# A change to a kernel

A Trainium2 kernel in Tile. Each change is traced through the code before it is run; then its result is given, and at the end why.

## The inputs

From the reference program:

~~~python
D_MODEL = 1024
BATCH = 1
SEQ = 2048
DEPTH = 1
GLA_HEADS = 4
GLA_DV = 96
GLA_DK = 48
GLA_QK = GLA_HEADS * GLA_DK
GLA_WIDTH = GLA_HEADS * GLA_DV
GLA_RANK = 16
GLA_TAU = 16.0
GLA_CHUNK = 64
DSA_HEADS = 4
DSA_HEAD_DIM = 64
DSA_WIDTH = DSA_HEADS * DSA_HEAD_DIM
DSA_IDX_HEADS = 8
DSA_IDX_DIM = 32
DSA_TOPK = 256
DSA_QBLOCK = 128
S5_GROUPS = 24
S5_GROUP_CH = 16
S5_STATE = 64
S5_WIDTH = S5_GROUPS * S5_GROUP_CH
D_MIX = GLA_WIDTH + DSA_WIDTH + S5_WIDTH
IN_SIZES = (GLA_QK, GLA_QK, GLA_WIDTH, GLA_RANK, GLA_WIDTH,
            DSA_WIDTH, DSA_WIDTH, DSA_WIDTH, DSA_IDX_HEADS * DSA_IDX_DIM, DSA_IDX_DIM, DSA_IDX_HEADS,
            S5_WIDTH)
D_IN = 2616
MOE_GROUPS = 4
MOE_EXPERTS_PER_GROUP = 8
MOE_EXPERTS = MOE_GROUPS * MOE_EXPERTS_PER_GROUP
MOE_TOPK = 2
MOE_HIDDEN = 512
MOE_BLOCK = 128
RMS_EPS = 1e-6
kernel_name = 'hybrid_gla_dsa_s5_hier_moe_block'
~~~

The reference program's inputs, by name, type and shape:

~~~text
x: float32 [1, 2048, 1024]
c: float32 [1, 1024]
ada_w: float32 [1, 1024, 6144]
ada_b: float32 [1, 6144]
norm1_g: float32 [1, 1024]
w_in: float32 [1, 1024, 2616]
gla_gate_w: float32 [1, 16, 192]
gla_gate_b: float32 [1, 192]
gla_norm_g: float32 [1, 96]
dsa_norm_g: float32 [1, 256]
s5_a_re: float32 [1, 24, 64]
s5_a_im: float32 [1, 24, 64]
s5_log_step: float32 [1, 24]
s5_b_re: float32 [1, 24, 64, 16]
s5_b_im: float32 [1, 24, 64, 16]
s5_c_re: float32 [1, 24, 16, 64]
s5_c_im: float32 [1, 24, 16, 64]
s5_d: float32 [1, 24, 16]
s5_glu_w: float32 [1, 384, 384]
s5_glu_b: float32 [1, 384]
s5_norm_g: float32 [1, 384]
w_out: float32 [1, 1024, 1024]
norm2_g: float32 [1, 1024]
router_grp_w: float32 [1, 1024, 4]
router_grp_b: float32 [1, 4]
router_exp_w: float32 [1, 1024, 32]
router_exp_b: float32 [1, 32]
exp_w_gate: float32 [1, 32, 1024, 512]
exp_w_up: float32 [1, 32, 1024, 512]
exp_w_down: float32 [1, 32, 512, 1024]
final_norm_g: float32 [1024]
~~~

## The kernel

This version passes the check below. Parts that the changes do not touch are left out, as marked.

~~~python
import math
from statistics import NormalDist
from contextlib import ExitStack
import concourse.bass as bass
import concourse.tile as tile
from concourse import mybir
F32 = mybir.dt.float32
F32R = mybir.dt.float32r
BF = mybir.dt.bfloat16
I32 = mybir.dt.int32
U32 = mybir.dt.uint32
AF = mybir.ActivationFunctionType
OP = mybir.AluOpType
AX = mybir.AxisListType.X
PSUM = bass.MemoryType.PSUM
DRAM = bass.MemoryType.DRAM
P = 128
T = 2048
D = 1024
KD = D // P
# ... lines 21 to 25 left out
GQ, GK, GV, GLR, GR = 0, 192, 384, 768, 784
DQ, DK_, DV_ = 1168, 1424, 1680
IQ, IK, IW, SU = 1936, 2192, 2224, 2232
# ... lines 29 to 31 left out
def body(tc, x, c, ada_w, ada_b, norm1_g, w_in, gla_gate_w, gla_gate_b, gla_norm_g, dsa_norm_g,
# ... lines 33 to 38 left out
    V, S, G, TE = nc.vector, nc.scalar, nc.gpsimd, nc.tensor
    con = es.enter_context(tc.tile_pool(name="con", bufs=1))
    dr = es.enter_context(tc.tile_pool(name="dr", bufs=1, space=DRAM))
    def rsqrt_(pool, ms, n, tag, rows=P):
        sh = pool.tile([P, n], I32, name="rs_i", tag=tag + "_i")
        y_ = pool.tile([P, n], F32, name="rs_y", tag=tag + "_y")
        t_ = pool.tile([P, n], F32, name="rs_t", tag=tag + "_t")
        sh, y, t, ms = sh[:rows], y_[:rows], t_[:rows], ms[:rows]
        V.tensor_scalar(sh, ms.bitcast(I32), 1, None, op0=OP.logical_shift_right)
        V.tensor_scalar(y.bitcast(I32), sh, -1, 0x5F3759DF, op0=OP.mult, op1=OP.add)
        for _ in range(3):
            V.tensor_mul(t, y, y)
            V.tensor_mul(t, t, ms)
            V.tensor_scalar(t, t, -0.5, 1.5, op0=OP.mult, op1=OP.add)
            V.tensor_mul(y, y, t)
        return y_
    jmp = con.tile([P, P], I32, name="jmp")
    G.iota(jmp, pattern=[[1, P]], base=0, channel_multiplier=-1)
    ident = con.tile([P, P], F32, name="ident")
    V.tensor_scalar(ident, jmp, 0.0, None, op0=OP.is_equal)
    ones = con.tile([P, P], F32, name="ones")
    V.memset(ones, 1.0)
    mod_d = dr.tile([6, D], F32, name="mod_d")
    modc = con.tile([P, 2, KD], F32, name="modc")
    mdx = ExitStack()
    mp = mdx.enter_context(tc.tile_pool(name="mod", bufs=1))
    mw = mdx.enter_context(tc.tile_pool(name="modw", bufs=6))
    mps = mdx.enter_context(tc.tile_pool(name="modp", bufs=1, space=PSUM))
    cc = mp.tile([P, KD], F32, name="cc")
    with nc.allow_non_contiguous_dma(reason="1024 numbers"):
        nc.sync.dma_start(cc, c[0].rearrange("(k p) -> p k", p=P))
    th = mp.tile([P, KD], F32, name="th")
    S.activation(th, cc, AF.Tanh, scale=0.5)
    V.scalar_tensor_tensor(cc, th, 1.0, cc, op0=OP.add, op1=OP.mult)
    sc = mp.tile([P, KD], F32, name="sc")
    V.tensor_scalar(sc, cc, 0.5, None, op0=OP.mult)
    aw = ada_w[0].rearrange("(k p) f -> p k f", p=P)
# ... lines 76 to 86 stand in the diff
        V.scalar_tensor_tensor(row, pr, 1.0 if q // 2 in (1, 4) else 0.0, ab, op0=OP.add, op1=OP.add)
        nc.sync.dma_start(mod_d[q // 2:q // 2 + 1, (q % 2) * 512:(q % 2) * 512 + 512], row)
        if q < 4:
            pcol = mps.tile([P, 4], F32, name="pcol", tag="pr", bufs=1, padded_shape=[P, 512])
            for m in range(4):
                TE.matmul(pcol[:, m:m + 1], row[:, m * P:(m + 1) * P], ones[0:1, 0:1], start=True, stop=True)
            V.tensor_copy(modc[:, q // 2, (q % 2) * 4:(q % 2) * 4 + 4], pcol)
    for q in range(4):
        modulate(q)
    g1c = con.tile([P, KD], F32, name="g1c")
    with nc.allow_non_contiguous_dma(reason="1024 numbers"):
        nc.sync.dma_start(g1c, norm1_g[0].rearrange("(k p) -> p k", p=P))
    gain = con.tile([P, KD], F32, name="gain")
    V.tensor_mul(gain, modc[:, 1], g1c)
    C1 = 256
    hT_d = dr.tile([KD, P, T], F32, name="hT_d")
    u_d = dr.tile([T, 384], F32, name="u_d")
    v_d = dr.tile([T, 384], F32, name="v_d")
    r_d = dr.tile([T, 384], F32, name="r_d")
    dv_d = dr.tile([T, 256], F32, name="dv_d")
    gqk_d = dr.tile([4, P, T], F32, name="gqk_d")
    dqk_d = dr.tile([4, P, T], F32, name="dqk_d")
    lr_d = dr.tile([16, T], F32, name="lr_d")
    mask_d = dr.tile([NB, P, T], BF, name="mask_d")
    score_d = dr.tile([NB, P, T], F32, name="score_d")
    wsrc = w_in[0].rearrange("(k p) f -> p k f", p=P)
    def split(dst_hi, dst_lo, src):
        S.activation(dst_hi, src, AF.Copy)
        V.tensor_sub(dst_lo, src, dst_hi.bitcast(F32))
    def mm3(ps, st, mv, k, last, first=0):
# ... lines 117 to 139 stand in the diff
            mm3(ps[:, :N], (xh(k), xl(k)), (w2[0][:, k, :N], w2[1][:, k, :N]), k, KD - 1)
        ot = pool.tile([P, 512], F32, name="ot", bufs=2)
        off = 0
        for _, n, dst, c0 in job:
            o, p_ = ot[:, off:off + n], ps[:, off:off + n]
            if dst is r_d:
                S.activation(o, p_, AF.Tanh, scale=0.5)
                V.scalar_tensor_tensor(o, o, 1.0, p_, op0=OP.add, op1=OP.mult)
            else:
                S.activation(o, p_, AF.Copy)
            nc.sync.dma_start(dst[b * P:(b + 1) * P, c0:c0 + n], o)
            off += n
    fail = con.tile([P, NB], F32, name="fail")
    V.memset(fail, 0.0)
    caus = con.tile([P, P], F32, name="caus")
    V.tensor_scalar(caus, jmp, 0.0, -BIG, op0=OP.is_gt, op1=OP.mult)
    iota8 = con.tile([P, 8], F32, name="iota8")
    G.iota(iota8, pattern=[[1, 8]], base=0, channel_multiplier=0, allow_small_or_imprecise_dtypes=True)
    smu = con.tile([P, NB], F32, name="smu")
    ssq = con.tile([P, NB], F32, name="ssq")
    p1x = ExitStack()
    ts_ = p1x.enter_context(tc.tile_pool(name="ts", bufs=1, side="right"))
    s1c = p1x.enter_context(tc.tile_pool(name="s1c", bufs=1, side="right"))
    s1 = p1x.enter_context(tc.tile_pool(name="s1", bufs=2, side="right"))
    s1p = p1x.enter_context(tc.tile_pool(name="s1p", bufs=1, space=PSUM, side="right"))
    eps = ts_.tile([P, T], F32, name="eps")
    G.iota(eps, pattern=[[1, T]], base=0, channel_multiplier=0, allow_small_or_imprecise_dtypes=True)
    G.tensor_scalar(eps, eps, -2.0 ** -100, 0.0, op0=OP.mult, op1=OP.add)
# ... lines 168 to 185 stand in the diff
        V.tensor_add(sb[:, nk - P:nk], sb[:, nk - P:nk], caus)
        nc.sync.dma_start(score_d[b, :, :nk], sb[:, :nk])
    sel = s1c.tile([P, 2, 4, 4, 32], F32R, name="sel")
    zs = s1.tile([P, 2, 4, 4, 32], F32, name="zs", tag="ht")
    V.memset(zs, 0.0)
    for h in range(4):
        for j in range(4):
            V.tensor_copy(zs[:, j // 2, h, j], ident[:, h * 32:(h + 1) * 32])
    V.tensor_copy(sel, zs)
    sel = sel.rearrange("p j h r c -> p j h (r c)")
    selk = s1c.tile([64, P], F32R, name="selk")
    for j in range(2):
        V.tensor_copy(selk[:, j * 64:(j + 1) * 64], ident[0:64, 0:64])
    wi = [s1c.tile([P, KD, 328], F32R, name=f"wi{j}") for j in range(2)]
    wst = s1.tile([P, KD, 72], F32, name="wst", bufs=1)
    G.memset(wst, 0.0)
    nc.sync.dma_start(wst[:, :, 0:32], wsrc[:, :, IK:IK + 32])
    with nc.allow_non_contiguous_dma(reason="narrow columns"):
# ... lines 204 to 210 stand in the diff
        t0 = ch * C1
        xs = []
        ss = s1.tile([P, 2], F32, name="ss")
        jk = s1.tile([P, D], BF, name="jk", bufs=1)
        for i in range(2):
            xi = s1.tile([P, D], F32, name="xi", bufs=3)
            nc.sync.dma_start(xi, x[0, t0 + i * P:t0 + (i + 1) * P])
            S.activation(jk, xi, AF.Square, accum_out=ss[:, i:i + 1])
            xs.append(xi)
        V.tensor_scalar(ss, ss, 1.0 / D, EPS, op0=OP.mult, op1=OP.add)
        rs = rsqrt_(s1, ss, 2, "rs1")
        for i in range(2):
            G.tensor_scalar(xs[i], xs[i], rs[:, i:i + 1], 0.0, op0=OP.mult, op1=OP.add)
        xh = s1.tile([P, KD, C1], F32R, name="xh")
        xl = s1.tile([P, KD, C1], F32R, name="xl", bufs=1)
        for k0 in range(0, KD, 4):
            ht = s1.tile([P, KD * P], F32, name="ht", tag="ht").rearrange("p (k c) -> p k c", c=C1)
            for k in range(k0, k0 + 4):
                pt = s1p.tile([P, 2, C1], F32, name="pt", tag="pt", bufs=2)[:, 0]
                for i in range(2):
                    TE.transpose(pt[:, i * P:(i + 1) * P], xs[i][:, k * P:(k + 1) * P], ident)
                S.activation(ht[:, k - k0], pt, AF.Identity, scale=gain[:, k:k + 1], bias=modc[:, 0, k:k + 1])
            V.tensor_copy(xh[:, k0:k0 + 4], ht)
            G.tensor_sub(xl[:, k0:k0 + 4], ht, xh[:, k0:k0 + 4].bitcast(F32))
            nc.sync.dma_start(hT_d[k0:k0 + 4, :, t0:t0 + C1].rearrange("k p t -> p k t"), ht)
        iqs = ts_.tile([P, 8, C1], F32R, name="iqs", bufs=2)
        for m in (2, 0, 1):
            M = P if m < 2 else 72
            pp = s1p.tile([P, C1], F32, name="pp", bufs=1)
            for k in range(KD):
                mm3(pp[:M], [w[:, k, m * P:m * P + M] for w in wi], (xh[:, k], xl[:, k]), k, KD - 1)
            if m < 2:
                qh = s1.tile([P, 2, C1], F32R, name="qh", bufs=1)
                split(qh[:, 0], qh[:, 1], pp)
                for h in range(0, 4, 2):
                    pq = s1p.tile([P, 2, C1], F32, name="pq", tag="pt", bufs=2)
# ... lines 247 to 249 left out
                    if h:
                        S.activation(iqs[:, m * 4 + h:m * 4 + h + 2], pq, AF.Copy)
                    else:
                        V.tensor_copy(iqs[:, m * 4 + h:m * 4 + h + 2], pq)
            else:
                kh = s1.tile([P, C1], F32R, name="kh", bufs=1)
                split(kh[0:32], kh[32:64], pp[0:32])
                pq = s1p.tile([P, 2, C1], F32, name="pq", tag="pt", bufs=2)[:, 0]
                TE.matmul(pq, selk, kh[0:64], start=True, stop=True)
                V.tensor_copy(iks[:, t0:t0 + C1], pq)
                lr = s1.tile([16, C1], F32, name="lr", bufs=1)
                S.activation(lr, pp[32:48], AF.Copy)
                nc.sync.dma_start(lr_d[:, t0:t0 + C1], lr)
                iw = s1.tile([8, C1], F32, name="iw", bufs=1)
                V.tensor_copy(iw, pp[64:72])
                pw = s1p.tile([P, 2, C1], F32, name="pw", tag="pt", bufs=2)[:, :, 0:8]
                for i in range(2):
                    TE.transpose(pw[:, i], iw[:, i * P:(i + 1) * P], ident[0:8, 0:8])
                S.activation(iwa[:, ch * 2:ch * 2 + 2], pw, AF.Abs, scale=1.0 / 16.0)
                S.activation(iws[:, ch * 2:ch * 2 + 2], pw, AF.Sign)
        for i in range(2):
            if ch * 2 + i >= 2:
                scores(ch * 2 + i, iqs, i)
        for i in range(2):
            cs = slice(i * P, (i + 1) * P)
            tok_block(TOK[0], ch * 2 + i, lambda k: xh[:, k, cs], lambda k: xl[:, k, cs], wj, s1,
                      s1p.tile([P, 512], F32, name="pj", bufs=1))
# ... lines 277 to 281 left out
    mdx.close()
# ... lines 283 to 291 left out
    with tc.tile_pool(name="gg", bufs=1, side="right") as gg, \
            tc.tile_pool(name="ggp", bufs=2, space=PSUM, side="right") as ggp:
# ... lines 294 to 316 left out
        S.activation(ta, ta, AF.Exp, scale=-1.0)
        S.activation(ta, ta, AF.Ln, bias=1.0)
# ... lines 319 to 328 left out
    PI = math.pi
    scx = ExitStack()
    sc_ = scx.enter_context(tc.tile_pool(name="s5c", bufs=1))
    shf = sc_.tile([P, LC, P], F32, name="shf")
    with tc.tile_pool(name="s5a", bufs=1, side="right") as s5, \
            tc.tile_pool(name="s5ap", bufs=1, space=PSUM, side="right") as s5p:
# ... lines 335 to 341 left out
        def exp_(o, v, shape):
            n_, r_, w_ = [s5.tile(shape, F32, name=f"ex{j}", tag=f"ex{j}_{shape[1]}", bufs=1) for j in range(3)]
            e_ = s5.tile(shape, I32, name="exi", tag=f"exi_{shape[1]}", bufs=1)
# ... lines 345 to 361 left out
        V.tensor_scalar(x1, ar, dt, None, op0=OP.mult)
        V.tensor_scalar(x2, ai, dt, None, op0=OP.mult)
        def sincos(ang, mul):
# ... lines 365 to 373 left out
            S.activation(co, z, AF.Sin, scale=0.5)
# ... lines 375 to 395 left out
        V.tensor_scalar(t1, x1, float(LC), None, op0=OP.mult)
# ... lines 397 to 441 left out
        for j, X in enumerate((X0, X1)):
# ... lines 443 to 456 left out
        def bc(v, n=GC):
            return v[:, :, None].to_broadcast([P, v.shape[1], n])
# ... lines 459 to 469 left out
            V.tensor_scalar(shf[:, i], jmp, -float((LC - 1 - i) * GC), None, op0=OP.is_equal)
    NE, TW = 32, 8
    tab_d = dr.tile([NE * T, TW], F32, name="tab_d")
    h2_d = dr.tile([T + 1, D], F32, name="h2_d")
    yp_d = dr.tile([T + 1, D], F32, name="yp_d")
    iota32 = con.tile([P, NE], F32, name="iota32")
    G.iota(iota32, pattern=[[1, NE]], base=0, channel_multiplier=0, allow_small_or_imprecise_dtypes=True)
    tokc = con.tile([P, NB], F32, name="tokc")
    G.iota(tokc, pattern=[[P, NB]], base=0, channel_multiplier=1, allow_small_or_imprecise_dtypes=True)
    with tc.tile_pool(name="ini", bufs=1, side="right") as ini:
        t0_ = ini.tile([P, NE * T // P, TW], F32, name="t0_")
        G.memset(t0_, 0.0)
        G.memset(t0_[:, :, 0:1], float(T))
        tab0 = nc.sync.dma_start(tab_d.rearrange("(p n) w -> p n w", p=P), t0_)
        z0 = ini.tile([1, D], F32, name="z0")
        G.memset(z0, 0.0)
        nc.sync.dma_start(h2_d[T:T + 1], z0)
        nc.sync.dma_start(yp_d[T:T + 1], z0)
# ... lines 488 to 512 stand in the diff
            for k0 in range(0, KD, 4):
                xr = fp.tile([P, 4, C1], F32, name="xr", tag="xr", bufs=4)
                nc.sync.dma_start(xr, hT_d[k0:k0 + 4, :, t0:t0 + C1].rearrange("k p t -> p k t"))
                for j in range(2):
                    xx[j].append(fp.tile([P, 4, C1], F32R, name=f"xx{j}", bufs=3))
                S.activation(xx[0][-1], xr, AF.Copy)
                G.tensor_sub(xx[1][-1], xr, xx[0][-1].bitcast(F32))
            if feat:
                ft = fp.tile([P, 4, C1], F32, name="ft", tag="xr", bufs=4)
                for m in range(4):
                    pp = fpp.tile([P, C1], F32, name="pp", bufs=2)
                    for k in range(KD):
                        mm3(pp, [w[:, k, m * P:(m + 1) * P] for w in w2],
                            (xx[0][k // 4][:, k % 4], xx[1][k // 4][:, k % 4]), k, KD - 1)
                    S.activation(ft[:, m], pp, AF.Copy)
                nc.sync.dma_start(job[1][:, :, t0:t0 + C1].rearrange("m p t -> p m t"), ft)
            else:
                for i in range(2):
                    cs = slice(i * P, (i + 1) * P)
                    tok_block(job, ch * 2 + i, lambda k: xx[0][k // 4][:, k % 4, cs],
                              lambda k: xx[1][k // 4][:, k % 4, cs], w2, fp,
                              fpp.tile([P, 512], F32, name="pj", bufs=2))
    tkx = ExitStack()
    tk = tkx.enter_context(tc.tile_pool(name="tk", bufs=1, side="right"))
    scr_len = [7 * P, 26 * P, 42 * P, 58 * P]
    def select(g):
# ... lines 539 to 552 left out
        for n, b in enumerate(blks):
# ... lines 554 to 569 left out
        V.scalar_tensor_tensor(hb, sd, 7.0, mu, op0=OP.mult, op1=OP.add)
# ... lines 571 to 577 left out
        for it in range(NIT):
            V.tensor_scalar(nt, t, -1.0, None, op0=OP.mult)
            na = n_b // 2
            for n, b in enumerate(blks):
                nk = (b + 1) * P
                if n < na:
                    j1 = tk.tile([P, T], BF, name="j1", bufs=1)
                    S.activation(j1[:, :nk], scr_ap(b), AF.Sign, bias=nt[:, n:n + 1], accum_out=cnt[:, n:n + 1])
                else:
                    j2 = tk.tile([P, T], BF, name="j2", bufs=1)
                    V.tensor_scalar(j2[:, :nk], scr_ap(b), t[:, n:n + 1], None,
# ... lines 589 to 619 left out
        for n, b in enumerate(blks):
            nk = (b + 1) * P
            pen = tk.tile([P, T], F32, name="pen", bufs=1)
            V.tensor_scalar(pen[:, :nk], scr_ap(b), lo[:, n:n + 1], None, op0=OP.is_lt, op1=OP.add,
                            accum_out=cnt[:, n:n + 1])
            V.scalar_tensor_tensor(pen[:, :nk], pen[:, :nk], -4.0 * BIG, scr_ap(b), op0=OP.mult, op1=OP.subtract)
            wn, fn = w[:, n:n + 1], f[:, n:n + 1]
            V.tensor_scalar(wn, cnt[:, n:n + 1], -1.0, float(nk - TOPK), op0=OP.mult, op1=OP.add)
            V.tensor_scalar(fn, wn, -1.0, None, op0=OP.add)
            top = tk.tile([P, 8], F32, name="top", bufs=2)
            V.max(top, pen[:, :nk])
# ... lines 631 to 635 left out
        V.tensor_tensor(up, ntau, pv, op=OP.is_equal)
        V.scalar_tensor_tensor(up, w, 0.5, up, op0=OP.is_gt, op1=OP.mult)
        for n, b in enumerate(blks):
# ... lines 639 to 641 left out
        for n, b in enumerate(blks):
            nk = (b + 1) * P
            mk = tk.tile([P, T], BF, name="mk", bufs=3)
            V.tensor_scalar(mk[:, :nk], scr_ap(b), ntau[:, n:n + 1], -BIG, op0=OP.is_lt, op1=OP.mult)
            nc.sync.dma_start(mask_d[b, :, :nk], mk[:, :nk])
    J0, J1, J2, J3 = TOK[1], (GQ, gqk_d), TOK[2], (DQ, dqk_d)
# ... lines 648 to 667 left out
    with tc.tile_pool(name="fb", bufs=1) as fb, tc.tile_pool(name="fbp", bufs=1, space=PSUM) as fbp:
        pf = fbp.tile([P, NB], F32, name="pf")
        TE.matmul(pf, ones, fail, start=True, stop=True)
# ... lines 671 to 676 left out
        with tc.For_i(0, nf, 1):
            for b in range(2, NB):
                nk = (b + 1) * P
                _, (fv,) = nc.values_load_multi_w_load_instructions(fi[0:1, b:b + 1], min_val=0, max_val=1)
                with tc.If(fv > 0):
                    sa = fb.tile([P, T], F32, name="sa")
                    sb_ = fb.tile([P, T], F32, name="sb_")
                    nc.sync.dma_start(sa[:, :nk], score_d[b, :, :nk])
                    cur, oth = sa, sb_
                    for _r in range(TOPK // 8):
                        t8 = fb.tile([P, 8], F32, name="t8")
                        V.max(t8, cur[:, :nk])
                        V.match_replace(out=oth[:, :nk], in_to_replace=t8, in_values=cur[:, :nk], imm_value=-3.0e38)
                        cur, oth = oth, cur
                    mk = fb.tile([P, T], BF, name="mkf")
                    V.tensor_scalar(mk[:, :nk], cur[:, :nk], -2.0e38, -BIG, op0=OP.is_gt, op1=OP.mult)
                    nc.sync.dma_start(mask_d[b, :, :nk], mk[:, :nk])
# ... lines 694 to 696 left out
    con2 = es.enter_context(tc.tile_pool(name="con2", bufs=1, side="right"))
# ... lines 698 to 702 left out
    V.tensor_scalar(tri, jmp, 0.0, None, op0=OP.is_gt)
    s5x = ExitStack()
    s5p = s5x.enter_context(tc.tile_pool(name="s5p", bufs=1, space=PSUM))
    with tc.tile_pool(name="s5", bufs=2) as s5:
        ud = u_d.rearrange("(h n i) c -> n h i c", h=2, i=LC)
        yd = y_d.rearrange("(h n i) c -> n h i c", h=2, i=LC)
        for gb in range(NG // GB):
# ... lines 710 to 712 left out
            for h in range(2):
                u0 = s5.tile([P, LC, GB * GC], F32, name="u0", bufs=1)
                nc.sync.dma_start(u0, ud[:, h, :, gc])
                S.activation(un[:, h].rearrange("p g j c -> p j g c"),
                             u0.rearrange("p j (g c) -> p j g c", g=GB), AF.Copy)
            va, vb, za, zb = [s5.tile([P, GB, LC, GC], F32, name=f"{n_}", bufs=1 if n_ < "w" else 2)
                              for n_ in ("va", "vb", "za", "zb")]
            for k in range(LC):
                for dst, f0, s0, f1, s1_, sub, slot, pw_ in (
                        (va, B0, 1, B1, 1, False, LC - 1 - k, k), (vb, B0, 1, B1, -1, True, LC - 1 - k, k),
                        (za, X0, 1, X1, -1, True, k, k + 1), (zb, X1, 1, X0, 1, False, k, k + 1)):
                    E_ = G if dst is va or dst is vb else V
                    t4 = s5.tile([P, GB, GC], F32, name="t4g" if E_ is G else "t4v")
                    pr_, pi_ = pa[:, pw_, gs], pb[:, pw_, gs]
                    if dst is vb:
                        pr_, pi_ = pi_, pr_
                    E_.tensor_mul(dst[:, :, slot], f0[:, gs], bc(pr_))
                    E_.tensor_mul(t4, f1[:, gs], bc(pi_))
                    (E_.tensor_sub if sub else E_.tensor_add)(dst[:, :, slot], dst[:, :, slot], t4)
# ... lines 732 to 746 left out
            for g in range(GB):
# ... lines 748 to 750 left out
                S.activation(win[:, g], pt, AF.Copy)
# ... lines 752 to 759 left out
            for i in range(LC):
                pm = s5p.tile([P, GB, GC], F32, name="pm", tag="a", bufs=4)
                TE.matmul(pm, shf[:, i], kt, start=True, stop=True)
                S.activation(mk_[:, :, i], pm, AF.Copy)
            yo = s5.tile([P, 2, LC, GB * GC], F32, name="yo", bufs=1)
            NS_ = 3
            for g0 in range(0, GB, NS_):
                ut, xa, xb, gt = [s5.tile([P, NS_, NCK], F32, name=z) for z in ("ut", "xa", "xb", "gt")]
                p1 = s5.tile([P, 2, NS_, NCK], F32, name="p1")
                ss_ = slice(g0, g0 + NS_)
                for n in range(NS_):
                    pu = s5p.tile([P, NCK], F32, name="pu", tag="a", bufs=4)
                    for h in range(2):
                        TE.transpose(pu[:, h * P:(h + 1) * P], un[:, h, g0 + n].rearrange("p j c -> p (j c)"), ident)
                    S.activation(ut[:, n], pu, AF.Copy)
                for n in range(NS_):
                    px = s5p.tile([P, 2, NCK], F32, name="px", tag="a", bufs=4)
                    for j in range(2):
                        TE.matmul(px[:, j], win[:, g0 + n, j], ut[:, n], start=True, stop=True)
                    V.tensor_mul(xa[:, n], px[:, 0], ct[:, g0 + n])
                    V.tensor_mul(xb[:, n], px[:, 1], st[:, g0 + n])
                G.tensor_add(xa, xa, xb)
                for n in range(NS_):
                    gg = gb * GB + g0 + n
# ... lines 784 to 789 left out
                for n in range(NS_):
                    g = g0 + n
                    py = s5p.tile([P, 2, P], F32, name="py", tag="a", bufs=4)
# ... lines 793 to 800 left out
                    S.activation(yo[:, :, :, g * GC:(g + 1) * GC], py.rearrange("p h (i c) -> p h i c", i=LC), AF.Copy)
# ... lines 802 to 811 left out
    dc = dcx.enter_context(tc.tile_pool(name="dc", bufs=1))
    dst = dsx.enter_context(tc.tile_pool(name="dst", bufs=1))
# ... lines 814 to 823 left out
    with tc.tile_pool(name="glc", bufs=1) as glc, tc.tile_pool(name="gl", bufs=2) as gl, \
            tc.tile_pool(name="glp", bufs=1, space=PSUM) as glp:
# ... lines 826 to 832 left out
        for q4 in range(NB // 4):
# ... lines 834 to 837 left out
            for i in range(4):
# ... lines 839 to 841 left out
                S.activation(sq, sq, AF.Tanh, scale=math.sqrt(2.0 / math.pi) * 0.044715)
# ... lines 843 to 847 left out
                S.activation(yt, pt, AF.Copy)
# ... lines 849 to 852 left out
                S.activation(sq, sq, AF.Tanh, scale=0.5)
# ... lines 854 to 860 left out
            for k in range(3):
# ... lines 862 to 864 left out
                S.activation(mt[:, :, k], pt.rearrange("p (b t) -> p b t", b=4), AF.Copy, scale=ngc[:, k:k + 1])
            nc.sync.dma_start(mixT_d[q4 * 4:q4 * 4 + 4, :, 3:6].rearrange("b p k t -> p b k t"), mt)
    with tc.tile_pool(name="gac", bufs=1, side="right") as gac, tc.tile_pool(name="ga", bufs=2, side="right") as ga, \
            tc.tile_pool(name="gap", bufs=1, space=PSUM, side="right") as gap:
# ... lines 869 to 873 left out
        V.tensor_scalar(gcol, gcol, 0.5, None, op0=OP.mult)
        am = gac.tile([P, P], F32, name="am")
        V.tensor_scalar(am, jmp, 0.0, None, op0=OP.is_ge)
# ... lines 877 to 881 left out
        def gla_prep(ch):
            t0 = ch * C1
            o = Ctx()
            o.gq = ga.tile([P, 4, C1], F32, name="gq")
            nc.sync.dma_start(o.gq, gqk_d[:, :, t0:t0 + C1].rearrange("m p t -> p m t"))
            o.enb = ga.tile([P, 2, C1], F32, name="enb")
            nc.sync.dma_start(o.enb, bc_d[:, :, t0:t0 + C1].rearrange("m p t -> p m t"))
            o.vt = ga.tile([P, 2, 384], F32, name="vt")
            nc.sync.dma_start(o.vt, v_d[t0:t0 + C1].rearrange("(b p) c -> p b c", p=P))
            o.rt = ga.tile([P, 2, 384], F32, name="rt")
            nc.sync.dma_start(o.rt, r_d[t0:t0 + C1].rearrange("(b p) c -> p b c", p=P))
            o.eb, o.kd = [ga.tile([P, 2, C1], F32, name=n_) for n_ in ("eb", "kd")]
            S.activation(o.eb, o.enb, AF.Exp, scale=1.0 / 16.0)
            S.activation(o.enb, o.enb, AF.Exp, scale=-1.0 / 16.0)
# ... lines 896 to 903 left out
        def gla_block(o, i):
# ... lines 905 to 909 left out
            S.activation(kt, pt, AF.Copy)
# ... lines 911 to 939 left out
        def gla_tail(o, ch):
            t0 = ch * C1
# ... lines 942 to 948 left out
            for k in range(3):
                pt = gap.tile([P, C1], F32, name="ptk", tag="a", bufs=2)
                for i in range(2):
                    TE.transpose(pt[:, i * P:(i + 1) * P], o.rt[:, i, k * P:(k + 1) * P], ident)
                S.activation(mt[:, :, k], pt.rearrange("p (b t) -> p b t", b=2), AF.Copy, scale=gcol[:, k:k + 1])
            nc.sync.dma_start(mixT_d[ch * 2:ch * 2 + 2, :, 0:3].rearrange("b p k t -> p b k t"), mt)
        NC_ = T // C1
# ... lines 956 to 964 left out
    for ch in range(NCH):
        cs = slice(ch * CH, (ch + 1) * CH)
        for p_ in range(2):
            kd = dst.tile([P, 2, CH], F32, name="kd", bufs=1)
# ... lines 969 to 971 left out
            S.activation(KH[:, p_ * 2:p_ * 2 + 2, cs], kd, AF.Copy)
# ... lines 973 to 975 left out
        vr = dst.tile([P, 4, HS, 64], F32, name="vr", bufs=1)
        nc.sync.dma_start(vr, dv_d[cs].rearrange("(b p) (h d) -> p b h d", p=P, h=HS))
        bs = slice(ch * 4, ch * 4 + 4)
        for b in range(4):
            S.activation(vv[:, ch * 4 + b, :, 0], vr[:, b], AF.Copy)
# ... lines 981 to 989 left out
    def route(b0, n, pps):
        pool = con2
        bs = slice(b0, b0 + n)
        def rt(shape, nm, d=F32):
            return pool.tile([P, RB] + shape, d, name=nm, tag="r_" + nm, bufs=1)[:, 0:n]
# ... lines 995 to 1000 left out
        gm, gp, gi, w1, w2, d1, e1, e2, q1, q2 = [sm(z) for z in
                                                  ("gm", "gp", "gi", "w1", "w2", "d1", "e1", "e2", "q1", "q2")]
        t4, o4 = rt([4], "t4"), rt([4], "o4")
        V.tensor_reduce(gm, g4, op=OP.max, axis=AX)
        V.tensor_sub(t4, g4, bc(gm, 4))
        V.tensor_scalar(o4, t4, 0.0, None, op0=OP.is_equal)
        S.activation(t4, t4, AF.Exp)
        V.tensor_reduce(gp, t4, op=OP.add, axis=AX)
# ... lines 1009 to 1011 left out
        V.tensor_reduce(gi, o4, op=OP.min, axis=AX)
        V.tensor_scalar(gi, gi, 9.0, None, op0=OP.add)
# ... lines 1014 to 1026 left out
        V.tensor_scalar(w1, d1, 1.0, None, op0=OP.add)
        V.reciprocal(w1, w1)
        V.tensor_mul(w1, w1, gp)
        V.tensor_mul(w2, w1, d1)
        O1, O2, pre = rt([NE], "O1"), rt([NE], "O2"), rt([NE], "pre")
        i32b = iota32[:, None, :].to_broadcast([P, n, NE])
        V.tensor_tensor(O1, i32b, bc(e1, NE), op=OP.is_equal)
        V.tensor_tensor(O2, i32b, bc(e2, NE), op=OP.is_equal)
# ... lines 1035 to 1039 left out
        TE.matmul(pq, tri, M2, start=True, stop=False)
        TE.matmul(pq, ones, cum[:, 0:n], start=False, stop=True)
        V.tensor_copy(cum[:, 0], cum[:, n])
        V.tensor_mul(pre, pq, O1)
        V.tensor_reduce(q1, pre, op=OP.add, axis=AX)
        V.tensor_mul(pre, pq, O2)
        V.tensor_reduce(q2, pre, op=OP.add, axis=AX)
        for s_, (ea, eb_, qa, qb, wa) in enumerate(((e1, e2, q1, q2, w1), (e2, e1, q2, q1, w2))):
# ... lines 1048 to 1055 left out
            for i in range(n):
# ... lines 1057 to 1061 left out
                scat.append(st)
    wox = ExitStack()
    wop = wox.enter_context(tc.tile_pool(name="wop", bufs=1, side="right"))
    wor = []
    for k in (0, 1, 2, 5, 6, 7, 3, 4):
        wor.append(wop.tile([P, D], F32, name=f"wor{k}"))
        nc.sync.dma_start(wor[-1], w_out[0, k * P:(k + 1) * P])
    with tc.tile_pool(name="da", bufs=2) as da, tc.tile_pool(name="dp", bufs=1, space=PSUM) as dp:
        for b0 in range(0, NB, 2):
            nks = [(b0 + 1) * P, (b0 + 2) * P]
            qs, mks = [], []
            for i in range(2):
# ... lines 1074 to 1080 left out
                mks.append(mk)
# ... lines 1082 to 1088 left out
                S.activation(qh, qd, AF.Copy)
                for e in range(2):
                    h_, l_ = slice(e * 64, (e + 1) * 64), slice((1 - e) * 64, (2 - e) * 64)
                    S.activation(Q[h_, e], qd[h_, e], AF.Copy)
                    G.tensor_sub(Q[l_, e], qd[l_, e], qh[l_, e].bitcast(F32))
                qs.append(Q)
            sm = da.tile([P, 2, HS], F32, name="sm")
            pf = dp.tile([P, 2, HS, 64], F32, name="pf", bufs=1)
            for h in range(HS):
# ... lines 1098 to 1100 left out
                for i in range(2):
                    nk = nks[i]
                    pr = da.tile([P, T], F32, name="pr", bufs=4)
                    mx = da.tile([P, 4], F32, name="mx", bufs=4)
                    for n, s0 in enumerate(range(0, nk, 512)):
                        sl = min(512, nk - s0)
                        ps = dp.tile([P, 512], F32, name="ps", bufs=3)
                        TE.matmul(ps[:, :sl], qs[i][:, e, p_], KH[:, h, s0:s0 + sl], start=True, stop=False)
                        TE.matmul(ps[:, :sl], qs[i][hs, e, p_], KL[hs, p_, s0:s0 + sl], start=False, stop=True)
                        V.tensor_tensor_reduce(out=pr[:, s0:s0 + sl], in0=ps[:, :sl], in1=mks[i][:, s0:s0 + sl],
                                               op0=OP.add, op1=OP.max, scale=1.0, scalar=-3.0e38,
                                               accum_out=mx[:, n:n + 1])
                    nn = (nk + 511) // 512
# ... lines 1114 to 1116 left out
                    S.activation(pr[:, :nk], pr[:, :nk], AF.Exp, bias=mx[:, 0:1], scale=0.125,
                                 accum_out=sm[:, i, h:h + 1])
                    prs.append(pr)
                po = dp.tile([P, 2, P], F32, name="po", bufs=1)
                for k0 in range(0, b0 + 2, 2):
                    kn = 2
                    pt = dp.tile([P, 2, 2, P], F32, name="pt", bufs=3)
                    for k in range(kn):
                        for i in range(2):
                            if k0 + k <= b0 + i:
                                TE.transpose(pt[:, k, i], prs[i][:, (k0 + k) * P:(k0 + k + 1) * P], ident)
                    ph = da.tile([P, 2, 2, P], F32R, name="ph", bufs=3)
                    pl = da.tile([P, 2, 2, P], F32R, name="pl", bufs=3)
                    if k0 == b0:
                        for k in range(2):
                            S.activation(ph[:, k, k:], pt[:, k, k:], AF.Copy)
                            V.tensor_sub(pl[:, k, k:], pt[:, k, k:], ph[:, k, k:].bitcast(F32))
                    else:
                        S.activation(ph, pt, AF.Copy)
                        V.tensor_sub(pl, pt, ph.bitcast(F32))
                    for k in range(kn):
                        kt = k0 + k
# ... lines 1139 to 1144 left out
                S.activation(oT, po, AF.Copy)
# ... lines 1146 to 1148 left out
            on = da.tile([P, 2, HS, 64], F32, name="on")
# ... lines 1150 to 1163 left out
            for k in range(2):
                S.activation(mt[:, :, k], pt[:, k], AF.Copy, scale=dgc[:, k:k + 1])
# ... lines 1166 to 1175 left out
    with tc.tile_pool(name="a2c", bufs=1) as ac, tc.tile_pool(name="a2", bufs=2) as a2, \
            tc.tile_pool(name="a2p", bufs=1, space=PSUM) as ap_:
        wo = [ac.tile([P, KD, D], F32R, name=f"wo{j}") for j in range(2)]
        for k in range(KD):
            S.activation(wo[0][:, k], wor[k], AF.Copy)
# ... lines 1181 to 1195 left out
        def out_tail(b, x1):
            hT = a2.tile([P, KD, P], F32, name="hT", bufs=1)
            for k0 in range(0, KD, 4):
                pt = ap_.tile([P, 4, P], F32, name="pt", bufs=2)
                for k in range(4):
                    TE.transpose(pt[:, k], x1[:, (k0 + k) * P:(k0 + k + 1) * P], ident)
                S.activation(hT[:, k0:k0 + 4], pt, AF.Copy)
# ... lines 1203 to 1209 left out
        for b in range(NB):
            nk = (b + 1) * P
# ... lines 1212 to 1214 left out
            nc.sync.dma_start(xb, x[0, b * P:nk])
            mh = a2.tile([P, KD, P], F32R, name="mh")
            ml = a2.tile([P, KD, P], F32R, name="ml")
            S.activation(mh, mf, AF.Copy)
# ... lines 1219 to 1229 left out
            nc.sync.dma_start(yp_d[b * P:nk], x1)
# ... lines 1231 to 1237 left out
            nc.sync.dma_start(h2_d[b * P:nk], xn)
# ... lines 1239 to 1249 left out
    mo = es.enter_context(tc.tile_pool(name="mo", bufs=1))
# ... lines 1251 to 1258 left out
    with tc.tile_pool(name="rkp", bufs=1, space=PSUM) as rkp:
        pc = rkp.tile([P, NE], F32, name="pc")
        TE.matmul(pc, ones, cum[:, 0], start=True, stop=True)
# ... lines 1262 to 1283 left out
        V.scalar_tensor_tensor(tA, oh, 1.0, capr, op0=OP.mult, op1=OP.mult, accum_out=rc[:, 1:2])
# ... lines 1285 to 1293 left out
        TE.matmul(p4, oh, cc2, start=True, stop=True)
# ... lines 1295 to 1297 left out
        V.scalar_tensor_tensor(tA, capr, 1.0, i32, op0=OP.mult, op1=OP.mult, accum_out=cpc)
# ... lines 1299 to 1308 left out
        V.tensor_scalar(rid, rid, 32.0, None, op0=OP.add)
# ... lines 1310 to 1314 left out
        TE.matmul(p5, ones[0:NE, 0:1], fj[:, :, 0], start=True, stop=True)
        an = rk.tile([1, 1], F32, name="an")
        V.tensor_reduce(an, p5, op=OP.max, axis=AX)
        V.tensor_scalar(anyi, an, 0.5, float(NE * 16), op0=OP.is_gt, op1=OP.mult)
    mo3 = es.enter_context(tc.tile_pool(name="mo3", bufs=1))
    mx_ = es.enter_context(tc.tile_pool(name="mx", bufs=2))
    mps_ = es.enter_context(tc.tile_pool(name="mps", bufs=1, space=PSUM))
# ... lines 1322 to 1330 left out
    def lists(pool, pl, nr, key, nm=""):
# ... lines 1332 to 1338 left out
        for dst, tab in ((o_, rkr), (f_, cpr)):
            V.tensor_mul(q_, oh, tab[:, None, :].to_broadcast(sh))
            V.tensor_reduce(dst.rearrange("p n j -> p (n j)"), q_, op=OP.add, axis=AX)
        V.tensor_tensor(f_, f_, pl[:, :, :, 2], op=OP.is_le)
        V.scalar_tensor_tensor(o_, f_, 32.0, o_, op0=OP.mult, op1=OP.add)
        V.tensor_tensor(o_, o_, key, op=OP.is_lt)
# ... lines 1345 to 1348 left out
    def gather(C, pl, ix):
# ... lines 1350 to 1352 left out
        for j in range(nb):
# ... lines 1354 to 1356 left out
            xgs.append(xg)
        return n, nb, pl, ix, xgs
    def transpose(C, st, odd):
        n, nb, pl, ix, xgs = st
        xT = mx_.tile([P, KD, 2, C], F32R, name="xT", tag=f"xT{odd}", bufs=1, padded_shape=[P, KD, 2, CM[odd]])
        def part(j, k0):
            js = slice(j * n, j * n + n)
            pt = mps_.tile([P, 4, P], F32, name="pt", bufs=2)
            for k in range(4):
                TE.transpose(pt[:, k, :n], xgs[j][:n, (k0 + k) * P:(k0 + k + 1) * P], ident[:n, :n])
            S.activation(xT[:, k0:k0 + 4, 0, js], pt[:, :, :n], AF.Copy)
            V.tensor_sub(xT[:, k0:k0 + 4, 1, js], pt[:, :, :n], xT[:, k0:k0 + 4, 0, js].bitcast(F32))
        return xT, [lambda j=j, k0=k0: part(j, k0) for j in range(nb) for k0 in range(0, KD, 4)]
    def weights(e, q0):
        pcs = []
        for q in range(q0, q0 + 2):
            src = (exp_w_gate, exp_w_up)[q % 2] if q < 4 else exp_w_down
            kn, cw = (4, 256) if q < 4 else (2, 512)
            c0 = (q // 2 if q < 4 else q - 4) * cw
            for i in range(2):
                k0 = i * kn
                w = mx_.tile([P, kn, cw], F32, name="wraw", tag="wraw", bufs=7)
                nc.sync.dma_start(w, src[0, bass.ds(e, 1), k0 * P:(k0 + kn) * P, c0:c0 + cw].rearrange(
                    "e (k p) f -> p (e k) f", p=P))
                wh = mx_.tile([P, kn, cw], F32R, name="wh", tag="wh", bufs=10)
                wl = mx_.tile([P, kn, cw], F32R, name="wl", tag="wl", bufs=10)
                S.activation(wh, w, AF.Copy)
                (V if (q * 2 + i) % 12 in (0, 2, 3, 5, 6, 8, 9, 11) else G).tensor_sub(wl, w, wh.bitcast(F32))
                pcs.append((wh, wl))
        return pcs
    def gate_up(C, xT, wp, c):
        hid = mx_.tile([P, 2, 2, C], F32R, name="hid", tag=f"hid{c}", bufs=2 - c, padded_shape=[P, 2, 2, CM[0]])
        if C <= P:
# ... lines 1390 to 1398 left out
            def rest():
# ... lines 1400 to 1402 left out
                S.activation(hid[:, 0], pt[:, :, :C], AF.Copy)
# ... lines 1404 to 1406 left out
        for a in range(2):
# ... lines 1408 to 1419 left out
            for m in range(2):
                S.activation(ga_[:, m], pgs[m][:, 1], AF.Copy)
                V.tensor_add(ga_[:, m], ga_[:, m], pgs[m][:, 0])
            gas.append(ga_)
        S.activation(gas[0], gas[0], AF.Silu)
        V.tensor_mul(gas[0], gas[0], gas[1])
        S.activation(hid[:, 0], gas[0], AF.Copy)
        V.tensor_sub(hid[:, 1], gas[0], hid[:, 0].bitcast(F32))
        return hid, lambda: None
    def down(st, hid, wp):
        n, nb, pl, ix, xgs = st
        parts = []
        for j in range(nb):
# ... lines 1433 to 1435 left out
            parts.append(part)
        for c in range(2):
            cs = slice(c * 512, (c + 1) * 512)
            pds = [mps_.tile([P, 512], F32, name="pd", bufs=2) for j in range(nb)]
            for k0 in range(0, 4, 2):
                for j in range(nb):
                    js = slice(j * n, j * n + n)
                    for k in range(k0, k0 + 2):
# ... lines 1444 to 1449 left out
        for j, part in enumerate(parts):
# ... lines 1451 to 1453 left out
    def finish(st, parts):
# ... lines 1455 to 1457 left out
        for j, part in enumerate(parts):
# ... lines 1459 to 1462 left out
        for j, part in enumerate(parts):
# ... lines 1464 to 1468 left out
    def ahead(r):
        if r < NE:
            pl, ix, r0 = pls[r]
            sts.append(gather(CAP[r], pl[:, r - r0], ix[:, :, r - r0]))
# ... lines 1473 to 1476 left out
    def load(r):
        es_.append(nc.sync.value_load(ordi[0:1, r:r + 1], min_val=0, max_val=NE - 1))
# ... lines 1479 to 1485 left out
    es_.append(nc.sync.value_load(ordi[0:1, 0:1], min_val=0, max_val=NE - 1))
# ... lines 1487 to 1524 left out
    with tc.For_i(0, na, 1) as it:
# ... lines 1526 to 1528 left out
        with tc.If(fv > 0):
# ... lines 1530 to 1544 left out
            for c in range(2):
                h_, rest = gate_up(P, xT, weights(e, c * 2), c)
                rest()
                hid.append(h_)
# ... lines 1549 to 1555 left out
def kernel(**inputs):
# ... lines 1557 to 1561 left out
    for name in _INS:
        a = _np.ascontiguousarray(inputs[name])
        arrays[f"in_{name}_dram"] = a
        args.append(nc.dram_tensor(f"in_{name}_dram", a.shape, mybir.dt.from_np(a.dtype),
                                   kind="ExternalInput").ap())
    for i, (shape, dtype) in enumerate(_OUTS):
        args.append(nc.dram_tensor(f"out_{i}_dram", shape, mybir.dt.from_np(_np.dtype(dtype)),
# ... lines 1569 to 1573 left out
~~~

## The check

Each version is built for the chip and then run in the instruction-level simulator with its race detector on. The run must end, and the outputs must be finite and agree with the reference within bounds. A version can fail by a data race, a semaphore race, a deadlock, NaN or inf, wrong values, a read of memory that it has not written, or a refusal by the build. The simulator fills memory that was never written with NaN and refuses most reads of bytes that still belong to an earlier tile. Tile gives a tile its slot at its first write; tiles of one tag take their slots in the order in which the code first writes them, while other ready work may be reordered; a deadlock over slots is found when the kernel is built. The race detector takes semaphore waits and drains, with what follows from them, as order. Queue order serves between TensorE's matmuls and transposes, except in the row-tile case below; on another engine it does not order a compute instruction's write after an earlier compute instruction's read, whatever the distance. It also counts as data races, when nothing orders them, two engines on one PSUM bank and 32-partition quadrant, reads included; two matmuls from different row tiles of one tiling mode into one bank and quadrant; and two Pool instructions in which different Q7 cores both read or both write the same 16 partitions, the cores being counted from each operand's start partition. A wait on an engine's compute instruction covers its earlier compute instructions. Most reads of SBUF or PSUM bytes last written under another tensor's name are refused, padding included.

## Change 1, to the kernel above

~~~diff
--- before.py
+++ after.py
@@ -76,11 +76,20 @@
     def modulate(q):
         cs = slice(q * 512, q * 512 + 512)
         pr = mps.tile([1, 512], F32, name="pr", tag="pr", bufs=1)
+        acc = mp.tile([P, 512], F32, name="acc", bufs=1)
         for h in range(4):
             w = mw.tile([P, 2, 512], F32, name="w")
             nc.sync.dma_start(w, aw[:, h * 2:h * 2 + 2, cs])
             for k in range(2):
-                TE.matmul(pr, sc[:, h * 2 + k:h * 2 + k + 1], w[:, k], start=(h + k == 0), stop=(h + k == 4))
+                sk = sc[:, h * 2 + k:h * 2 + k + 1]
+                if q < 4:
+                    TE.matmul(pr, sk, w[:, k], start=(h + k == 0), stop=(h + k == 4))
+                elif h + k == 0:
+                    G.tensor_scalar(acc, w[:, k], sk, 0.0, op0=OP.mult, op1=OP.add)
+                else:
+                    G.scalar_tensor_tensor(acc, w[:, k], sk, acc, op0=OP.mult, op1=OP.add)
+        if q >= 4:
+            TE.matmul(pr, ones[:, 0:1], acc, start=True, stop=True)
         ab = mp.tile([1, 512], F32, name="ab", bufs=2)
         nc.sync.dma_start(ab, ada_b[0:1, cs])
         row = mp.tile([1, 512], F32, name="row", bufs=2)
@@ -117,23 +126,26 @@
         TE.matmul(ps, st[0], mv[0], start=(k == first), stop=False)
         TE.matmul(ps, st[0], mv[1], start=False, stop=False)
         TE.matmul(ps, st[1], mv[0], start=False, stop=(k == last))
-    def load_split(stage, dst, src, off=0, tag="wstage", bufs=2, eng=None):
-        cols = src.shape[2]
-        for c0 in range(0, cols, P):
-            n = min(P, cols - c0)
-            w = stage.tile([P, KD * P], F32, name="wstage", tag=tag, bufs=bufs).rearrange("p (k c) -> p k c", c=P)
-            nc.sync.dma_start(w[:, :, :n], src[:, :, c0:c0 + n])
-            S.activation(dst[0][:, :, off + c0:off + c0 + n], w[:, :, :n], AF.Copy)
-            (eng or G).tensor_sub(dst[1][:, :, off + c0:off + c0 + n], w[:, :, :n],
-                                  dst[0][:, :, off + c0:off + c0 + n].bitcast(F32))
+    def load_split(stage, dst, segs, n, off=0, tag="wstage", bufs=2, eng=None):
+        kn = KD * P // max(n, P) // (2 if n % P else 1)
+        kn = 1 << (kn.bit_length() - 1)
+        for k0 in range(0, KD, kn):
+            w = stage.tile([P, KD * P], F32, name="wstage", tag=tag, bufs=bufs)[:, 0:kn * n].rearrange(
+                "p (k c) -> p k c", k=kn)
+            for src, c0 in segs:
+                nc.sync.dma_start(w[:, :, c0:c0 + src.shape[2]], src[:, k0:k0 + kn])
+            d = [z[:, k0:k0 + kn, off:off + n] for z in dst]
+            S.activation(d[0], w, AF.Copy)
+            (eng or G).tensor_sub(d[1], w, d[0].bitcast(F32))
     TOK = [[(SU, 384, u_d, 0), (GV, 128, v_d, 0)],
            [(GV + 128, 256, v_d, 128), (GR, 256, r_d, 0)],
            [(GR + 256, 128, r_d, 256), (DV_, 256, dv_d, 0)]]
     def tok_weights(job, w2, stage, **kw):
-        off = 0
+        off, segs = 0, []
         for src, n, _, _ in job:
-            load_split(stage, w2, wsrc[:, :, src:src + n], off, **kw)
+            segs.append((wsrc[:, :, src:src + n], off))
             off += n
+        load_split(stage, w2, segs, off, **kw)
     def tok_block(job, b, xh, xl, w2, pool, ps):
         N = sum(n for _, n, _, _ in job)
         for k in range(KD):
@@ -168,18 +180,21 @@
     iks = ts_.tile([P, T], F32R, name="iks")
     iwa = ts_.tile([P, NB, 8], F32, name="iwa")
     iws = ts_.tile([P, NB, 8], F32, name="iws")
+    GS, GP_, RLB = 2, 9, 3
     def scores(b, iqs, i):
         nk = (b + 1) * P
         sb = ts_.tile([P, T], F32, name="sb", bufs=2)
-        for s0 in range(0, nk, 512):
-            sl = min(512, nk - s0)
+        segs = [(s0, min(512, nk - s0)) for s0 in range(0, nk, 512)]
+        for g0 in range(0, len(segs), GS):
             for h in range(8):
-                pi = s1p.tile([P, 512], F32, name="pi", bufs=3)
-                TE.matmul(pi[:, :sl], iqs[:, h, i * P:(i + 1) * P], iks[:, s0:s0 + sl], start=True, stop=True)
-                rl = ts_.tile([P, 512], F32, name="rl", bufs=3)
-                S.activation(rl[:, :sl], pi[:, :sl], AF.Relu, scale=iwa[:, b, h:h + 1])
-                V.scalar_tensor_tensor(sb[:, s0:s0 + sl], rl[:, :sl], iws[:, b, h:h + 1],
-                                       (eps if h == 0 else sb)[:, s0:s0 + sl], op0=OP.mult, op1=OP.add)
+                for j, (s0, sl) in enumerate(segs[g0:g0 + GS]):
+                    pi = s1p.tile([P, 512], F32, name="pi", bufs=3)
+                    TE.matmul(pi[:, :sl], iqs[:, h, i * P:(i + 1) * P], iks[:, s0:s0 + sl], start=True, stop=True)
+                    rl = ts_.tile([P, 512], F32, name="rl", bufs=RLB)
+                    S.activation(rl[:, :sl], pi[:, :sl], AF.Relu, scale=iwa[:, b, h:h + 1])
+                    (G if j == GP_ else V).scalar_tensor_tensor(
+                        sb[:, s0:s0 + sl], rl[:, :sl], iws[:, b, h:h + 1],
+                        (eps if h == 0 else sb)[:, s0:s0 + sl], op0=OP.mult, op1=OP.add)
         jq = ts_.tile([P, T // 4], BF, name="jq")
         for fn, acc in ((AF.Square, ssq), (AF.Copy, smu)):
             S.activation(jq[:, 0:nk // 4], sb[:, 0:nk:4], fn, accum_out=acc[:, b:b + 1])
@@ -204,7 +219,7 @@
         nc.sync.dma_start(wst[:, :, 32:48], wsrc[:, :, GLR:GLR + 16])
         nc.sync.dma_start(wst[:, :, 64:72], wsrc[:, :, IW:IW + 8])
     split(wi[0][:, :, 256:], wi[1][:, :, 256:], wst)
-    load_split(s1, wi, wsrc[:, :, IQ:IQ + 256], tag="ht", bufs=2)
+    load_split(s1, wi, [(wsrc[:, :, IQ:IQ + 256], 0)], 256, tag="ht", bufs=2)
     wj = [s1c.tile([P, KD, 512], F32R, name=f"wj{j}") for j in range(2)]
     tok_weights(TOK[0], wj, s1, tag="ht", bufs=2)
     def sweep1(ch):
@@ -488,25 +503,27 @@
     p2x = ExitStack()
     fp = p2x.enter_context(tc.tile_pool(name="fp", bufs=1))
     fpp = p2x.enter_context(tc.tile_pool(name="fpp", bufs=1, space=PSUM))
+    WB = 3
     def sweep2(job):
         w2 = [fp.tile([P, KD, 512], F32R, name=f"w2{j}") for j in range(2)]
         feat = isinstance(job, tuple)
         if not feat:
-            tok_weights(job, w2, fp)
+            tok_weights(job, w2, fp, bufs=WB)
         elif job[1] is dqk_d:
-            load_split(fp, w2, wsrc[:, :, job[0]:job[0] + 512])
+            load_split(fp, w2, [(wsrc[:, :, job[0]:job[0] + 512], 0)], 512, bufs=WB)
         else:
             wv = [w.rearrange("p k (h c) -> p k h c", c=64) for w in w2]
-            zz = fp.tile([P, KD * P], F32, name="zz", tag="wstage", bufs=2).rearrange("p (k h c) -> p k h c", k=KD, h=8)
+            zz = fp.tile([P, KD * P], F32, name="zz", tag="wstage", bufs=WB).rearrange("p (k h c) -> p k h c", k=KD, h=8)
             G.memset(zz, 0.0)
-            for j in range(2):
-                S.activation(wv[j][:, :, :, 48:], zz, AF.Copy)
-            for h in range(0, 8, 2):
-                w = fp.tile([P, KD * P], F32, name="wz", tag="wstage", bufs=2)[:, :KD * 96].rearrange(
-                    "p (k h c) -> p k h c", k=KD, h=2)
-                nc.sync.dma_start(w, wsrc[:, :, GQ + h * 48:GQ + h * 48 + 96].rearrange("p k (h d) -> p k h d", h=2))
-                S.activation(wv[0][:, :, h:h + 2, 0:48], w, AF.Copy)
-                G.tensor_sub(wv[1][:, :, h:h + 2, 0:48], w, wv[0][:, :, h:h + 2, 0:48].bitcast(F32))
+            for k0 in range(0, KD, 2):
+                for j in range(2):
+                    S.activation(wv[j][:, k0:k0 + 2, :, 48:], zz[:, k0:k0 + 2], AF.Copy)
+                w = fp.tile([P, KD * P], F32, name="wz", tag="wstage", bufs=WB)[:, :2 * 384].rearrange(
+                    "p (k h c) -> p k h c", k=2, h=8)
+                nc.sync.dma_start(w, wsrc[:, k0:k0 + 2, GQ:GQ + 384].rearrange("p k (h d) -> p k h d", h=8))
+                d = [z[:, k0:k0 + 2, :, 0:48] for z in wv]
+                S.activation(d[0], w, AF.Copy)
+                G.tensor_sub(d[1], w, d[0].bitcast(F32))
         for ch in range(T // C1):
             t0 = ch * C1
             xx = [[], []]
~~~

### Trace

1. Hunks in order.
- `modulate`: new tile `acc` [P,512] F32 in pool "mod". For q >= 4 the eight matmuls become Pool multiply-adds and one matmul into `pr`.
- `load_split` / `tok_weights`: staging is cut by k rows instead of columns. Tags "wstage" and "ht"; new arguments `segs` and `n`.
- `scores`: segments are grouped by `GS = 2`, with h outside the segment loop. Tags "pi" (3) and "rl" (3); engine choice through `GP_`.
- The call for `wi` uses the new signature.
- `sweep2`: `WB = 3` for "wstage", and the q/k gather is done by k pairs with `zz` kept longer.

2. `modulate`, q < 4. `start=(h + k == 0)` is true only at (0,0); `stop=(h + k == 4)` only at (3,1). These are the same eight matmuls as before. `acc` is declared but not written. A slot is given at the first write, so nothing waits on it.

3. `modulate`, q >= 4.
- Trip (0,0): `G.tensor_scalar(acc, w[:, k], sk, 0.0, op0=OP.mult, op1=OP.add)` gives acc = w*sk, so every byte of `acc` is written before any read.
- Trip (0,1): h+k = 1, so `scalar_tensor_tensor` gives (w*sk)+acc.
- Trip (1,0) also has h+k = 1 and accumulates. The `elif` hits once only.
- Trip (3,1) adds k row 7, with `sk = sc[:, 7:8]`.

The total is acc[p,f] = sum over k of sc[p,k]*w[p,k,f]. `TE.matmul(pr, ones[:, 0:1], acc, start=True, stop=True)` then sums over p with K=128, M=1, N=512, which is one bank. The mathematics is the old product with fp32 rounding changed only.

4. Are the Pool instructions ordered and legal?
- Each after the first reads `acc` in place. All operands start at partition 0 over 128 partitions, so each Q7 core touches its own 16, and Tile tracks the write/read pairs.
- No operand is in PSUM: `w`, `sc`, `acc` and `ones` are all SBUF, which meets the rule on the Trainium skill's PSUM page that GpSimd cannot touch PSUM.
- A [P,1] scalar on Pool already occurs as `rs[:, i:i + 1]` in `G.tensor_scalar`. The two-tensor form with a pointer scalar is new on this engine. The Trainium skill does not say that Pool lacks it, nor that it has it; this stays a small open risk.

5. Reuse of `acc`, bufs=1. The first write for q=5 must wait until q=4's matmul has read it. That matmul waits only on Pool work already issued and on the `pr` slot, freed by q=4's predecessor through V's `row`. No cycle appears. The `w` slots (six) are freed by Pool instead of TensorE; each Pool instruction needs only its own DMA and the former `acc`. The calls with q >= 4 stand in lines left out, before or at `mdx.close()`; their place is not seen.

6. Does 2 KiB more in "mod" fit in phase 1? Bytes per partition:
- con, printed tiles: jmp, ident, ones, caus 4*512; modc, fail, smu, ssq, tokc 5*64; g1c, gain, iota8 3*32; iota32 128. Total 2592.
- mod: 3*32 + ab 4096 + row 4096 + acc 2048 = 10336.
- modw: 6*4096 = 24576.
- ts: eps 8192, iks 8192, iwa and iws 1024, sb 16384, rl 6144, jq 1024, iqs 16384 = 57344.
- s1c: sel 4096, selk 512, wi 20992, wj 32768 = 58368.
- s1: ht 8192, wst 2304, ss 64, jk 2048, xi 12288, rs 192, xh 16384, xl 8192, qh 2048, kh, lr, iw 3072, ot 4096 = 58880.

The sum is 212096 against about 208 KiB (about 212,800), leaving about 700 bytes. It fits on the printed tiles. Further con tiles in omitted lines could eat into this; that cannot be seen, so the margin is thin rather than broken.

7. `load_split` by numbers.
- n=512 (TOK[0], TOK[1], dqk): kn = 1024//512 = 2, n%P = 0, so 2; 1 << (2-1) = 2. The slice is 0:1024 as (2,512). Trips k0 = 0,2,4,6.
- n=384 (TOK[2], 128+256): 1024//384 = 2, so 768 columns, k=2, c=384.
- n=256 (wi): kn = 4, trips 0 and 4.

Are all staged bytes written before the Copy? TOK[0]: segments 0..384 and 384..512. TOK[1]: 0..256, 256..512. TOK[2]: 0..128, 128..384. All are complete. The destination `z[:, k0:k0 + kn, off:off + n]` has off=0 and matches w's shape. In `tok_weights` the last argument passed positionally as n is the accumulated `off`, and `off` of `load_split` keeps 0. `wi` columns 256: are filled by the earlier `split`, disjoint from 0:256.

8. `scores`. For b=2, nk=384: one segment (0,384). For b=15: four segments, groups {0,1} and {2,3}. For each segment h=0 reads `eps` and later h read `sb` of the same columns, so the order of additions per element is unchanged. j is 0 or 1, never 9, so V always runs the accumulate and Pool is never chosen. Three `pi` banks in flight: each is freed by S's Relu. PSUM right and left: pt 2, pp 1, pi 3, pj 1, pr 1 = 8 banks, as before. All columns of sb up to nk are written before `caus` is added.

9. The gather in `sweep2`.
- `zz` viewed k=8,h=8 leaves c=16; `zz[:, k0:k0 + 2]` is [P,2,8,16] and `wv[j][:, k0:k0 + 2, :, 48:]` is [P,2,8,16].
- `w` is 768 elements as (2,8,48), filled by wsrc columns 0:384, that is, heads 0..7 of the old loop. It lands in `[..., 0:48]`, so head h keeps columns h*64..h*64+48. All eight k rows and 512 columns are covered.

10. Could slots block here? "wstage" has three: zz takes one until its k0=6 copies. w(0) and w(2) take the other two, and w(4) needs w(0) released, which needs S's Copy and Pool's subtract of w(0), neither dependent on later tiles. Even if w(4) had to wait for zz, the k0=6 zz copies depend on no later staging tile and can be scheduled as ready work. The question closes without a cycle.

11. `WB = 3` adds 4096 bytes in fp. Printed fp tiles: w2 32768, wstage 12288, xr 16384, xx 24576, ot 4096 = 90112. The neighbours "s5c" and "tk" are partly left out, so no total can be formed.

12. Weighing. No wrong index, race or unwritten read was found. The riskiest new access is the in-place Pool `acc`, closed by the `elif h + k == 0` write and the tracked dependence. Remaining risk lies with the build: about 700 bytes of visible slack, the fp growth, and the Pool form of `scalar_tensor_tensor`. The forecast is a pass, with a build refusal as the likeliest alternative.

Verdict before the run: it passes the check (chance of passing: 84 in 100).

### Result

The version was refused by the build.

~~~text
ValueError: I-559: Engine Pool is invalid for TensorScalarPtr instruction. Must be DVE. A scalar_tensor_tensor runs only on the Vector engine (DVE), and the compiler refuses the program. Use nc.vector.scalar_tensor_tensor
  line 1588, in kernel: body(tc, *args)
  line 296, in body: modulate(q)
  line 90, in modulate: G.scalar_tensor_tensor(acc, w[:, k], sk, acc, op0=OP.mult, op1=OP.add)
~~~

## Trying a fix

The message refuses `G.scalar_tensor_tensor` in `modulate`, line 90, reached from the call at line 296: the instruction must be on the Vector engine. Step 4 of the trace left this form open as a risk. The change wrote that line. For q >= 4 the trip (h,k) = (0,0) issues `G.tensor_scalar` without a refusal, and (0,1) is the first of seven trips to take the `else`. A repair that keeps the accumulation on Pool must supply w*sk plus `acc` in forms that Pool takes. `G.tensor_scalar` with a [P,1] scalar and `G.tensor_add` both stand in the passing kernel. Scaling `w[:, k]` in place needs no new tile, and keeps the accumulation on Pool as the change intended; V would move it. `scores` has the same slip, dormant: j is 0 or 1 and `GP_` is 9, so that choice is reduced to V.

~~~diff
--- before.py
+++ after.py
@@ -88,5 +88,6 @@
                     G.tensor_scalar(acc, w[:, k], sk, 0.0, op0=OP.mult, op1=OP.add)
                 else:
-                    G.scalar_tensor_tensor(acc, w[:, k], sk, acc, op0=OP.mult, op1=OP.add)
+                    G.tensor_scalar(w[:, k], w[:, k], sk, 0.0, op0=OP.mult, op1=OP.add)
+                    G.tensor_add(acc, acc, w[:, k])
         if q >= 4:
             TE.matmul(pr, ones[:, 0:1], acc, start=True, stop=True)
@@ -181,5 +182,5 @@
     iwa = ts_.tile([P, NB, 8], F32, name="iwa")
     iws = ts_.tile([P, NB, 8], F32, name="iws")
-    GS, GP_, RLB = 2, 9, 3
+    GS, RLB = 2, 3
     def scores(b, iqs, i):
         nk = (b + 1) * P
@@ -193,5 +194,5 @@
                     rl = ts_.tile([P, 512], F32, name="rl", bufs=RLB)
                     S.activation(rl[:, :sl], pi[:, :sl], AF.Relu, scale=iwa[:, b, h:h + 1])
-                    (G if j == GP_ else V).scalar_tensor_tensor(
+                    V.scalar_tensor_tensor(
                         sb[:, s0:s0 + sl], rl[:, :sl], iws[:, b, h:h + 1],
                         (eps if h == 0 else sb)[:, s0:s0 + sl], op0=OP.mult, op1=OP.add)
~~~

Both Pool forms are already accepted elsewhere. Each half of `w` is scaled once after its DMA and then added, with every operand starting at partition 0, so the cores keep their own partitions and Tile orders the steps. Seven more Pool instructions per q, no more space. The refusal stopped the build early, so it may hide one over space: phase 1 shows only about 700 spare bytes, and the total with `WB = 3` is unseen. A pass remains the likelier outcome. Chance of passing: 82 in 100.

The patched version passed the check.

The run confirms that `G.tensor_scalar` in place and `G.tensor_add` build on Pool here and that the outputs stay within bounds; the patched version was not run on a chip. The patch cures the fault for the check. It gives up only the fused form, at seven more Pool instructions per q. No run tested the `scores` edit alone. Space sufficed, but how much is left in the unseen pools is not shown.

## Why change 1 failed

The deciding rule comes from the message: a `scalar_tensor_tensor` runs only on the Vector engine, and the compiler refuses it on any other, whatever memory its operands are in. Before the change the eight products of each q were matmuls on TensorE, and every `scalar_tensor_tensor` in the printed lines was issued by V.

On a chip. The build refuses this version, so no program exists and nothing reaches a chip.

The trace in hindsight. Step 4 went wrong. It noticed that "The two-tensor form with a pointer scalar is new on this engine" and left it "a small open risk". The existing `G.tensor_scalar(xs[i], xs[i], rs[:, i:i + 1], ...)` is another instruction and proves nothing about the fused form. Step 12 ranked it last, behind two space questions, and the run of the patched version shows that neither of those was a fault.

The printed code held a hint. Elementwise Pool arithmetic in the printed lines of the passing kernel uses `tensor_scalar`, `tensor_sub`, `tensor_add` and `tensor_mul`, never the fused form. Step 8 found that `GP_ = 9` keeps the call off Pool in `scores`, yet drew nothing from it. The hint does not prove a refusal; the rule itself had to be known.

The byte sums of steps 6 and 11, the `kn` values of step 7 and the eight PSUM banks of step 8 recount correctly. None of them bore on the refusal. Step 5 has a slip that did not bear on it either: the last holder of the `pr` slot before q=4 is the `pcol` tile of q=3, of the same tag, so V's copy of `pcol` into `modc` frees the slot, not the instruction that writes `row`.

To carry over. When a change moves arithmetic to Pool, check each instruction kind against the engines that accept it, apart from its operands' memory: `scalar_tensor_tensor` is Vector only, whereas `tensor_scalar` with a `[P,1]` scalar and `tensor_add` built on Pool here.
